# Hybrid layer: attention, RWKV recurrence with chunked inverse, convolutional feed-forward network

A Trainium2 kernel in Tile, and a series of changes to it. Each change is traced through the code, then its result is given.

Large products run on TensorE in float32r: `split` and `split_w` cut an operand into a high and a low part, and `gemm_g` adds three matmuls per 128-row slice before each `yield`. The RWKV part works on eight pairs in four groups: `key`, `receptance`, `value` and `decay` build scaled rows, `gram` multiplies them, `inverse` solves a triangular system, and `chain` walks the `NCH` = 8 chunks of `C` = 64 positions. `steps` interleaves a chain with a fill of projections and gates, while `later` files callbacks by unit, and `work`, `first` and `slow` queue pieces that `give` runs one after another. These queues fix only the order in which the code issues instructions. Tile derives semaphores from the tile accesses and gives a tile its slot at its first write.

## The inputs

The reference program's inputs, by name, type and shape:

~~~text
x: float32 [1, 512, 1024]
c: float32 [1, 1024]
w_ada: float32 [1, 1024, 6144]
b_ada: float32 [1, 6144]
norm1_w: float32 [1, 1024]
w_in: float32 [1, 1024, 10016]
b_gate: float32 [1, 2048]
mu_shift: float32 [1, 3360]
w0: float32 [1, 1024]
w2: float32 [1, 64, 1024]
a0: float32 [1, 1024]
a2: float32 [1, 64, 1024]
g2: float32 [1, 160, 1024]
k_k: float32 [1, 1024]
k_a: float32 [1, 1024]
r_k: float32 [1, 16, 64]
lnx_w: float32 [1, 1024]
lnx_b: float32 [1, 1024]
w_att_out: float32 [1, 512, 1024]
w_rwkv_out: float32 [1, 1024, 1024]
w_o: float32 [1, 1024, 1024]
norm2_w: float32 [1, 1024]
w_up: float32 [1, 1024, 5632]
conv_w: float32 [1, 3, 5632]
conv_b: float32 [1, 5632]
w_down: float32 [1, 2816, 1024]
norm_f_w: float32 [1024]
~~~

## The kernel

This version passes the check below. Parts that the changes do not touch are left out, as marked.

~~~python
import heapq
import math
from collections import deque
from contextlib import ExitStack
import concourse.bass as bass
import concourse.tile as tile
from concourse import mybir
from concourse._compat import with_exitstack
from concourse.masks import make_identity
F32 = mybir.dt.float32
F32R = mybir.dt.float32r
AF = mybir.ActivationFunctionType
ALU = mybir.AluOpType
AX = mybir.AxisListType
PSUM = bass.MemoryType.PSUM
DRAM = bass.MemoryType.DRAM
P = 128
S = 512
D = 1024
KD = D // P
NT = S // P
FF = 2816
NFF = FF // P
ATT_W = 512
ATT_IN = 4608
RW_IN = 3360
GATE0 = ATT_IN + RW_IN
C = 64
NCH = S // C
BIG = 1e30
RMS_EPS = 1e-6
GN_EPS = 64e-5
HALF_DECAY = 0.5 * math.exp(-0.5)
HN = 100
LOG = 0
UNIT, SMALL = 0.7, 0.8
GAP = ((2, 2, 2),) * 3 + ((2, 1, 2),)
class Layer:
    def __init__(self, ctx, tc, ins, out, dbg=None):
        self.ctx, self.tc, self.nc = ctx, tc, tc.nc
        self.out, self.dbg = out, dbg
        for k, v in ins.items():
            setattr(self, k, v)
        self.uid = 0
        self.unit, self.small, self.px_at = 0, [], 0
        self.line, self.slow, self.free = deque(), deque(), 0.0
    def n(self, s):
        self.uid += 1
        return f"{s}_{self.uid}"
    def dump(self, name, src):
        if self.dbg and name in self.dbg:
            self.nc.sync.dma_start(self.dbg[name], src)
    def mm(self, out, lhsT, rhs, start, stop):
        return self.nc.tensor.matmul(out, lhsT, rhs, start=start, stop=stop)
    def tr(self, out, in_, start=True, stop=True):
# ... lines 56 to 58 left out
        )
    def gemm(self, out, lh, rh, kt, first=True, last=True):
        for k in range(kt):
            ah, al = lh(k)
# ... lines 63 to 65 left out
            self.mm(out, al, bh, False, last and k == kt - 1)
    def gemm_ks(self, out, lh, rh, ks, kt):
        for k in ks:
            ah, al = lh(k)
# ... lines 70 to 73 left out
        return ins
    def gemm_g(self, out, lh, rh, kt):
        for k in range(kt):
            ah, al = lh(k)
            bh, bl = rh(k)
            self.mm(out, ah, bh, k == 0, False)
            self.mm(out, ah, bl, False, False)
            self.mm(out, al, bh, False, k == kt - 1)
            yield
    def later(self, units, fn):
        self.uid += 1
        heapq.heappush(self.small, (self.unit + units, self.uid, fn))
    def work(self, *items):
        self.line.extend(items)
    def first(self, us, fn):
        self.line.appendleft((us, fn))
    def took(self, us):
        self.free -= us
    def give(self, us):
        self.free = min(self.free + us, UNIT)
        while self.free > 0 and (self.line or self.slow):
            self.step(self.line or self.slow)
    def step(self, line):
        us, fn = line.popleft()
        self.free -= us
        fn()
# ... lines 100 to 126 left out
    def go(self, fill, units):
        for _ in range(units):
            if not next(fill, False):
                break
    def steps(self, fill, *gens):
        for g in gens:
            for n in g:
                self.give(SMALL)
                self.go(fill, n)
    def load_w(self, src, kt, n, pool=None, size=1024, **kw):
        raw = (pool or self.wp).tile([P, size], F32, name=self.n("raw"), **(dict(tag="raw", bufs=2) | kw))
        v = raw[:, : kt * n].rearrange("p (k f) -> p k f", k=kt)
        self.nc.sync.dma_start(v, src.rearrange("(k p) f -> p k f", p=P))
        return v
    def split_w(self, raw, lo_eng=None, pool=None, tag="w", **kw):
# ... lines 142 to 144 left out
        for x in ("hi", "lo"):
            t = (pool or self.wp).tile([P, size], F32R, tag=tag + x, name=self.n(tag + x), **kw)
# ... lines 147 to 151 left out
    def wcol(self, src, kt, lo_eng=None):
        return self.split_w(self.load_w(src, kt, src.shape[1]), lo_eng)
    def consts(self):
        nc, ctx, tc = self.nc, self.ctx, self.tc
        self.cp = cp = ctx.enter_context(tc.tile_pool(name="cp", bufs=1))
        self.dr = ctx.enter_context(tc.tile_pool(name="dr", bufs=1, space=DRAM))
        self.ident = cp.tile([P, P], F32, name="ident")
        make_identity(nc, self.ident)
        self.ones = cp.tile([P, 1], F32, name="ones")
        nc.gpsimd.memset(self.ones, 1.0)
        self.mhalf = cp.tile([P, 1], F32, name="mhalf")
        nc.gpsimd.memset(self.mhalf, -0.5)
        self.cols = cp.tile([P, 4, P], F32, name="cols")
        self.col = {}
        mk = self.mask = cp.tile([P, 2, P], F32, name="mask")
# ... lines 167 to 180 left out
        self.cen = hmat(cp.tile([P, P], F32, name="cen"), -1.0 / 64)
        nc.gpsimd.tensor_tensor(self.cen, self.cen, self.ident, op=ALU.add)
        self.bones = cp.tile([P, P], F32R, name="bones")
        nc.vector.tensor_copy(self.bones, hmat(self.cols[:, 1, :], 1.0))
        self.sel2 = cp.tile([P, 2], F32, name="sel2")
# ... lines 186 to 188 left out
    def vec_cols(self, b, items, pr, pp, q):
        nc = self.nc
        rows = pr.tile([P, P], F32, name=f"rows{b}", tag=f"rows{b}")
# ... lines 192 to 205 left out
    def vec_rest(self, pr, pp):
# ... lines 207 to 215 left out
        def scaled(name, m, a):
            s = self.col[name]
            t = cp.tile([P, s.shape[1]], F32, name=self.n(name))
            nc.vector.tensor_scalar(t, s, m, a, op0=ALU.mult, op1=ALU.add)
            return t
# ... lines 221 to 229 left out
    def rstd(self, pool, src, n):
        nc = self.nc
        ss = pool.tile([P, 1], F32, tag="ss", name=self.n("ss"))
        jk = pool.tile([P, n], F32, tag="xn", name=self.n("jk"))
        nc.scalar.activation(jk, src, AF.Square, accum_out=ss)
        return self.rstd_of(pool, ss, n)
    def rstd_of(self, pool, ss, n):
        nc = self.nc
        v = pool.tile([P, 1], F32, tag="vv", name=self.n("vv"))
# ... lines 239 to 242 left out
        r = pool.tile([P, 1], F32, tag="rs", name=self.n("rs"))
        nc.gpsimd.tensor_tensor(r, v, self.mhalf, op=ALU.pow)
        return r
    def ada_step(self, acc, k, part, pool, **kw):
        nc = self.nc
        w = acc.shape[1]
        raw = pool.tile([P, w], F32, tag="araw", name=self.n("araw"), **kw)
# ... lines 250 to 255 left out
    def ada_cols(self, ps, acc, name, part):
# ... lines 257 to 259 left out
        t = self.cp.tile([P, nj], F32, name=name)
# ... lines 261 to 263 left out
    def ada_rest(self, accp, psp):
        nc = self.nc
        res = {}
        for part, name in ((2, "gt1"), (3, "sh2"), (4, "sc2"), (5, "gt2")):
            acc = accp.tile([P, D], F32, tag="acc", name=self.n("acc"))
# ... lines 269 to 274 left out
            else:
                row = accp.tile([1, D], F32, tag="row", name=self.n("row"), bufs=1)
# ... lines 277 to 282 left out
                d = self.dr.tile([1, D], F32, name=name + "_d")
# ... lines 284 to 286 left out
        self.g2c = self.cp.tile([P, KD], F32, name="g2c")
# ... lines 288 to 290 left out
    def norm_T(self, xn, n, hi, lo, g, b, pool, psp):
        nc = self.nc
        for kq in range(0, KD, 4):
# ... lines 294 to 296 left out
            for k in range(kq, kq + 4):
                t = pool.tile([P, P], F32, tag="hf", name=self.n("hf"))
# ... lines 299 to 305 left out
    def start(self, ctx):
        nc, tc = self.nc, self.tc
        self.hhi = self.hp.tile([P, KD, S], F32R, name="hhi")
        self.hlo = self.hp.tile([P, KD, S], F32R, name="hlo")
        ek = self.ek = ctx.enter_context(tc.tile_pool(name="ek", bufs=1, reuse_waits="tile"))
        es = ExitStack()
        st = es.enter_context(tc.tile_pool(name="st", bufs=2, side="right", reuse_waits="tile"))
        i_es = ExitStack()
        sx = i_es.enter_context(tc.tile_pool(name="sx", bufs=2, side="right", reuse_waits="tile"))
        sp = es.enter_context(tc.tile_pool(name="stps", bufs=2, space=PSUM, reuse_waits="tile"))
        psp = lambda s: sp.tile([P, 512], F32, tag="sp", name=self.n(s))
        self.vec_cols(0, [("c", self.c[0], 8), ("b_ada", self.b_ada[0], 48), ("norm1_w", self.norm1_w[0], 8)],
                      st, psp, nc.sync)
        xt = [sx.tile([P, D], F32, name=f"xt{i}", bufs=1) for i in range(NT)]
# ... lines 320 to 322 left out
        self.raws = [ek.tile([P, 2, 512], F32, tag="raw", name=self.n("raw"), bufs=4) for _ in range(4)]
        def ada_half(part, hf):
            acc = st.tile([P, 512], F32, tag="acc", name=self.n("acc"), bufs=4)
# ... lines 326 to 343 left out
        def scale(hf):
            sc = self.ada_cols(self.mmp("ada"), acc[hf][0], f"sc1{hf}", D + hf * 512)
            last = self.last_mm
            g = self.cp.tile([P, 4], F32, name=f"g1c{hf}")
# ... lines 348 to 351 left out
        def scaled(hf):
            for k in range(4 * hf, 4 * hf + 4):
                nc.scalar.activation(self.hhi[:, k, :], xnT[k], AF.Copy, scale=g1[k])
                nc.scalar.activation(xnT[k], xnT[k], AF.Copy, scale=g1[k])
                nc.gpsimd.tensor_tensor(self.hlo[:, k, :], xnT[k], self.hhi[:, k, :], op=ALU.subtract)
        def rows(k):
            if k % 2 == 0:
                w.append([self.wp.tile([P, 2, 512], F32R, tag="w" + x, name=self.n("w" + x)) for x in ("hi", "lo")])
            raw, wh, wl = [t[:, k % 2] for t in (self.raws[k // 2], *w[-1])]
            nc.scalar.copy(wh, raw)
            nc.gpsimd.tensor_tensor(wl, raw, wh, op=ALU.subtract)
# ... lines 363 to 369 left out
        def turn(k):
            ps = psp("tr")
            for i in range(NT):
                self.tr(ps[:, i * P : (i + 1) * P], xt[i][:, k * P : (k + 1) * P], i == 0, i == NT - 1)
            t = st.tile([P, S], F32, tag=f"xnT{k}", name=self.n("xnT"), bufs=1)
            nc.scalar.copy(t, ps)
            xnT.append(t)
        xnT = []
        pms = [sp.tile([P, 512], F32, tag=f"early{e}", name=self.n("early"), bufs=1) for e in range(4)]
# ... lines 379 to 413 left out
        for part in range(2):
            self.early.append(ek.tile([P, 2, S], F32, name=f"early{part}"))
# ... lines 416 to 422 left out
    def start_rest(self, pb):
        nc = self.nc
        ek, sh = self.ek, self.sh1
        for e in range(4):
            raw = [self.raws[k // 2][:, k % 2, e * P : e * P + P] for k in range(KD)]
            t = ek.tile([P, P], F32, tag="esum", name=self.n("esum"), bufs=4)
# ... lines 429 to 432 left out
        bias = self.cp.tile([P, 4], F32, name="ebias")
# ... lines 434 to 438 left out
    def hT(self, k):
        return self.hhi[:, k, :], self.hlo[:, k, :]
    def attention(self, tick):
        nc, tc = self.nc, self.tc
        self.att_d = self.dr.tile([P, 4, S], F32, name="att_d")
        st_d = [self.dr.tile([S, 16], F32, name=f"st_d{i}") for i in range(2)]
        with ExitStack() as es:
            ap = es.enter_context(tc.tile_pool(name="ap", bufs=1, reuse_waits="tile"))
            wk = es.enter_context(tc.tile_pool(name="awk", bufs=2, reuse_waits="tile"))
            ps = es.enter_context(tc.tile_pool(name="aps", bufs=2, space=PSUM, reuse_waits="tile"))
            m0 = ap.tile([P, 256], F32, name="m0")
            m12 = ap.tile([P, 256], F32, name="m12")
# ... lines 451 to 458 left out
            res = ap.tile([P, 4], F32, name="res")
# ... lines 460 to 463 left out
            o = [ap.tile([P, 4, ATT_W], F32, name="o0")]
            stt = [ap.tile([P, 4, 2, 8], F32, name=f"stat{i}") for i in range(2)]
            def proj_T(g, part, hf, perm):
                t = wk.tile([P, 2, S], F32, tag=f"qk{part}{g}", name=self.n("qk"), bufs=1)
# ... lines 468 to 481 left out
            def proj_V(hf):
                t = wk.tile([P, 4, 256], F32, tag="v0", name=self.n("v"), bufs=2)
                raw = [self.load_w(self.w_in[0][q * 512 : q * 512 + 512, 1024 + hf * 256 :][:, :256], 4, 256, self.ek,
                                   tag="wvraw", bufs=2) for q in range(2)]
                hi, lo = [self.ek.tile([P, 2048], F32R, tag="wv" + x, name=self.n("wv"), bufs=1).rearrange(
# ... lines 487 to 503 left out
            def proj_V12(hf):
                t = wk.tile([P, 4, 512], F32, tag="v12", name=self.n("v12"), bufs=1)
                hi = [self.ek.tile([P, 2, 512], F32R, tag="raw", name=self.n("wvhi"), bufs=4) for _ in range(4)]
                lo4 = [self.ek.tile([P, 2048], F32R, tag="wv" + x, name=self.n("wvlo"), bufs=1).rearrange(
                    "p (k f) -> p k f", f=512) for x in ("hi", "lo")]
                lo = [lo4[c // 2][:, 2 * (c % 2) : 2 * (c % 2) + 2] for c in range(4)]
                for c in range(4):
                    raw = self.ek.tile([P, 2, 512], F32, tag="wvraw", name=self.n("wvraw"), bufs=2)
# ... lines 512 to 529 left out
            def attend(gi, hf, blocks, mask, V, order=[(n, (0, 1)) for n in range(4)]):
                for n, tiles in order:
                    po = ps.tile([P, 256], F32, tag="po", name=self.n("po"))
                    for i in tiles:
                        pt = ps.tile([P, 2, 256], F32, tag="pt", name=self.n("pt"))
                        width = None
                        for h in range(2):
# ... lines 537 to 539 left out
                            sc = ps.tile([P, 256], F32, tag="sc", name=self.n("sc"))
                            for j, (q, kk, col) in enumerate(prods):
                                self.mm(sc[:, col : col + kk.shape[1]], q, kk, j == 0, j == len(prods) - 1)
                            sm = wk.tile([P, 256], F32, tag="sm", name=self.n("sm"))
# ... lines 544 to 547 left out
                            pr = wk.tile([P, 256], F32, tag="pr", name=self.n("pr"))
# ... lines 549 to 553 left out
                        pts = wk.tile([P, 2, 256], F32, tag="pts", name=self.n("pts"))
# ... lines 555 to 576 left out
            def room(x):
                n = self.n("pk")
                hd = lambda t: [t[:, h] for h in range(2)]
                if x == 0:
                    return [hd(wk.tile([P, 2, S], F32R, tag=t, name=n + t, bufs=1)) for t in ("qk02", "qk12", "v12")]
                if x == 1:
                    o = ap.tile([P, 2, 2, S], F32R, tag="o1", name=n)
                    return [[o[:, y, h] for h in range(2)] for y in range(2)] + [
                        [wk.tile([P, S], F32R, tag="attT", name=n + f"a{h}") for h in range(2)]]
                return [hd(self.ek.tile([P, 2, S], F32R, tag="raw", name=n + str(y), bufs=4)) for y in range(3)]
# ... lines 587 to 592 left out
            self.start_rest(ps.tile([P, 256], F32, tag="po", name=self.n("bias")))
            for hf in (1, 0):
                q, k, v = qkv[hf]
                if hf == 0:
                    for i in range(2):
                        pks[0, i] = pack(q, k, i, room(2 - i))
                def blk0(i, h, rows, n):
                    lo = max(0, n - 1) * P
                    w = (n + 1) * P - lo
# ... lines 602 to 608 left out
            o.append(ap.tile([P, 4, ATT_W], F32, tag="o1", name="o1"))
            for hf in range(2):
# ... lines 611 to 613 left out
                if hf == 0:
                    self.vec_rest(ap, lambda s: ps.tile([P, 512], F32, tag="pt", name=self.n(s)))
                def blk12(i, h, rows, n):
                    sl = slice(n * P, (n + 1) * P)
                    return [(q1[rows, i, sl], k1[rows, i, sl], 0), (q2[rows, i, sl], k2[rows, i, sl], P)], 0, 256
# ... lines 619 to 621 left out
            oth = [ap.tile([P, 4, 2, 8], F32, name=f"oth{i}") for i in range(2)]
# ... lines 623 to 627 left out
            for gi in range(2):
                a, b = stt[gi], oth[gi]
                t = lambda s: ap.tile([P, 4, 8], F32, name=f"{s}{gi}")
# ... lines 631 to 645 left out
            for i in range(4):
                pa = ps.tile([P, S], F32, tag="pt", name=self.n("pa"))
# ... lines 648 to 651 left out
                t = wk.tile([P, S], F32, tag="attT", name=self.n("attT"))
                nc.scalar.copy(t, pa)
                nc.sync.dma_start(self.att_d[:, i, :], t)
        self.dump("att", self.att_d)
    def shift(self, ps, mu, omu, out, rows=P):
        nc = self.nc
        t = self.shbuf[self.shi % len(self.shbuf)]
# ... lines 659 to 663 left out
    def rwkv(self, tail):
        nc, tc = self.nc, self.tc
        es = self.rw_ctx = ExitStack()
        rp = self.rp = es.enter_context(tc.tile_pool(name="rp", bufs=1, reuse_waits="tile"))
        self.cw = es.enter_context(tc.tile_pool(name="cw", bufs=2, reuse_waits="tile"))
        gpool = lambda es, g: es.enter_context(tc.tile_pool(name=f"gp{g}", bufs=4, reuse_waits="tile"))
        gp1 = gpool(es, 1)
        self.cps = es.enter_context(tc.tile_pool(name="cps", bufs=1, space=PSUM, reuse_waits="tile"))
        self.y_d = self.dr.tile([P, KD, S], F32, name="y_d")
        self.mbd = [rp.tile([P, P], F32, name=f"mbd{i}") for i in range(4)]
        self.lw = rp.tile([P, S], F32R, name="lw")
        self.la = rp.tile([P, S], F32R, name="la")
        self.sg0h = rp.tile([P, S], F32R, name="sg0h")
        self.sg0l = rp.tile([P, S], F32R, name="sg0l")
        self.sg1 = rp.tile([96, S], F32R, name="sg1")
        self.ip = es.enter_context(tc.tile_pool(name="ip", bufs=1, reuse_waits="tile"))
# ... lines 680 to 682 left out
        self.half = self.ip.tile([P, 2], F32, name="half")
        nc.vector.tensor_reduce(self.half, self.ident.rearrange("p (q s y) -> p s q y", q=4, s=2), axis=AX.XY,
                                op=ALU.add)
        pre = ExitStack()
        self.pp = rp = pre.enter_context(tc.tile_pool(name="pp", bufs=1, reuse_waits="tile"))
        self.pps = pre.enter_context(tc.tile_pool(name="pps", bufs=1, space=PSUM, reuse_waits="tile"))
        self.shbuf = [rp.tile([P, S + 1], F32, name="sh0")]
        self.shi = 0
        for t in self.shbuf:
            nc.vector.memset(t[:, 0:1], 0.0)
        self.one0 = rp.tile([P, NCH, C + 1], F32, name="one0")
        nc.gpsimd.memset(self.one0, 1.0)
        nc.gpsimd.memset(self.one0[:, :, 0:1], 0.0)
        self.l2l = rp.tile([P, 2, P], F32R, name="l2l")
# ... lines 697 to 721 left out
        T = mybir.EngineType
# ... lines 723 to 739 left out
    def psx(self, s):
        return self.pps.tile([P, 512], F32, tag="px", name=self.n(s), bufs=2)
    def rcol(self, c0, n):
        return self.wcol(self.w_in[0][:, c0 : c0 + n], KD, lo_eng=self.nc.vector)
    def lora(self):
# ... lines 745 to 747 left out
        def rates(w):
            pm = self.mmp("lw")
            yield from self.gemm_g(pm, lambda k: (w[0][:, k, :], w[1][:, k, :]), self.hT, KD)
            t = pp.tile([P, S], F32, tag="k", name=self.n("lt"), bufs=2)
# ... lines 752 to 760 left out
        def gate(w, n, mu, omu):
            pm = self.mmp("lg") if n == P else self.cps.tile([P, 512], F32, tag="t", name=self.n("lg"))
            yield from self.gemm_g(pm[:n, :], lambda k: (w[0][:, k, :], w[1][:, k, :]), self.hT, KD)
            t = pp.tile([P, S], F32, tag="km", name=self.n("lt"))
            t = t[:n, :]
            def parts():
                if n == P:
                    self.split(t, self.sg0h, self.sg0l)
                else:
                    nc.scalar.copy(self.sg1[:32, :], t)
                    nc.scalar.copy(self.sg1[64:96, :], t)
                    nc.vector.tensor_tensor(self.sg1[32:64, :], t, self.sg1[:32, :], op=ALU.subtract)
            def half():
                nc.scalar.activation(t, t, AF.Tanh, scale=0.5)
                nc.vector.tensor_scalar(t, t, 0.5, 0.5, op0=ALU.mult, op1=ALU.add)
            self.work((0.75, lambda: self.shift(pm, mu, omu, t, rows=n)), (0.5, half), (0.7, parts))
# ... lines 777 to 780 left out
    def early_gate(self, m):
        def body(w):
            t = yield from self.gate(m, lambda: self.pp.tile([P, S], F32, tag="km", name=self.n("gs")), self.mmp, w)
            d = self.dr.tile([P, S], F32, name=f"gate_d{m}")
            self.nc.scalar.dma_start(d, t)
            self.gd[m] = d
        return 0, lambda: self.gate_w(m), body
    def decay_go(self):
        self.decay_free = True
        if self.decay_next:
            fn, self.decay_next = self.decay_next, None
            fn()
    def pair(self, g, i):
# ... lines 794 to 797 left out
        t512 = lambda s, pool=pp, **kw: pool.tile([P, S], F32, tag=s, name=self.n(s), **kw)
        c8 = lambda a: a.rearrange("p (t e j) -> p t e j", e=2, j=C)
        fl = lambda a: a.rearrange("p c j -> p (c j)")
        half = lambda s, f: [gp.tile([P] + f, F32, tag=s, name=self.n(s)) for q in range(2)]
        d = self.prs[g][i]
        d["m"] = m
        def proj(x, nm, w):
            pm = self.mmp(nm)
            yield from self.gemm_g(pm, lambda k: (w[0][:, k, :], w[1][:, k, :]), self.hT, KD)
            return pm
        def shifted(pm, x, out):
            self.shift(pm, self.col["mu"][:, x * 8 + m : x * 8 + m + 1], self.omu[:, x * 8 + m : x * 8 + m + 1], out)
        def halves(t, x):
            f = t.rearrange("p (t e) n -> p t (e n)", e=2)
            if x == 0:
                f = f.rearrange("p t (a b) -> p t a b", b=64)
                return f[:, :, 0:4:3, :]
            return f[:, :, 64:192].rearrange("p t (e j) -> p t e j", e=2)
        def decay():
# ... lines 817 to 822 left out
            def prods():
# ... lines 824 to 829 left out
                cs = pp.tile([P, NCH, C + 1], F32, tag="cs", name=self.n("cs"))
# ... lines 831 to 843 left out
            def exps(cs):
                ein = t512("ein")
                nc.scalar.activation(ein.rearrange("p (c j) -> p c j", j=C), cs[:, :, 1:], AF.Exp, scale=HALF_DECAY)
                nc.scalar.activation(cs, cs, AF.Exp, scale=-HALF_DECAY)
                d["pc"] = pc = gp.tile([P, NCH], F32, tag="pc", name=self.n("pc"))
                nc.gpsimd.tensor_copy(pc, cs[:, :, C])
                d["pin"] = cs[:, :, 1:].rearrange("p (t e) j -> p t e j", e=2)
                d["pex"] = cs[:, :, :C].rearrange("p (t e) j -> p t e j", e=2)
                d["ein"] = ein
                self.first(0.7, lambda: mul(d["fb"], d["fb"], ein))
                self.work(*lines)
            self.decay_next = lambda: self.first(0.6, low)
            if self.decay_free:
                self.decay_go()
        def weights(x, low=False):
            def w():
                if low:
                    l2 = pp.tile([P, 2, P], F32, tag="l2", name=self.n("l2"))
# ... lines 862 to 864 left out
                    d["l2"] = l2, pp.tile([P, 2, P], F32R, tag="l2h", name=self.n("l2h"))
# ... lines 866 to 870 left out
        lines = d["lines"] = []
        def work(*todo):
            if "ein" in d:
                self.work(*todo)
            else:
                lines.extend(todo)
        def key(w):
            d["ar"] = gp.tile([P, NCH, P], F32, tag="ar", name=self.n("ar"), bufs=2)
            d["bkt"] = half("bkt", [4, P])
            pm = yield from proj(1, "k", w)
            def shift_k():
                k = d["k"] = t512("k", bufs=2)
                shifted(pm, 1, k)
                d["kk2"] = t512("kk2")
                nc.scalar.activation(d["kk2"], k, AF.Square, scale=ch(self.col["k_k"]))
                self.later(2, norm)
            def a_row():
                nc.vector.scalar_tensor_tensor(halves(d["ar"], 1), c8(d["k"]), ch(self.kkn), d["pex"],
                                               op0=ALU.mult, op1=ALU.mult)
            def k_row():
                d["bk"] = pp.tile([P, NCH, P], F32, tag="bk", name=self.n("bk"))
                mul(halves(d["bk"], 0), c8(d["fk"]), c8(d["ein"]))
            def b_row():
                mul(halves(d["bk"], 1), c8(d["k"]), c8(d["fb"]))
                self.later(2, lambda: turn(0))
                self.later(4, lambda: turn(1))
            def turn(q):
                pt = self.psx("pt")
                for cc in range(4):
                    self.tr(pt[:, cc * P : (cc + 1) * P], d["bk"][:, 4 * q + cc, :], cc == 0, cc == 3)
                nc.scalar.copy(fl(d["bkt"][q]), pt)
            def norm():
                pn = self.psx("pn")
                for t in range(4):
                    self.mm(pn[:, 2 * t : 2 * t + 2], d["kk2"][:, t * P : (t + 1) * P], self.sel2, t == 0, t == 3)
                if i == 0:
                    self.sqs[g] = gp.tile([P, 16], F32, tag="sq", name=self.n("sq"), bufs=1)
                for x in range(2):
                    nc.scalar.copy(self.sqs[g][64 - 64 * x : 128 - 64 * x, 8 * i : 8 * i + 8],
                                   pn[64 * x : 64 * x + 64, :8])
            work((0.75, shift_k), (0.7, a_row), (0.7, lambda: mul(d["fk"], d["k"], d["fk"])),
                 (0.7, k_row), (0.7, b_row))
        def receptance(w):
            pm = yield from proj(0, "r", w)
            if i == 0:
                self.gts[g] = gp.tile([P, 2, 16, P], F32, tag="gt", name=self.n("gt"), bufs=1)
            d["gt"] = gt = self.gts[g][:, :, 8 * i : 8 * i + 8, :]
            def shift_r():
                d["r"] = t512("k", bufs=2)
                shifted(pm, 0, d["r"])
            def r_row():
                mul(halves(d["ar"], 0), c8(d["r"]), d["pin"])
                self.later(2, lambda: gram(0))
                self.later(4, lambda: gram(1))
            def r_k():
                rkp = t512("kk2")
                d["rk"] = rh, rl = [pp.tile([P, S], F32R, tag=x, name=self.n(x)) for x in ("rh", "rl")]
                nc.vector.scalar_tensor_tensor(rkp, d["r"], ch(self.col["r_k"]), d["fk"], op0=ALU.mult, op1=ALU.mult)
                nc.scalar.copy(rh, rkp)
                self.decay_go()
                self.first(0.7, lambda: nc.vector.tensor_tensor(rl, rkp, rh, op=ALU.subtract))
            def gram(q):
                pg = [self.psx(f"pg{h}") for h in range(2)]
                for cc in range(4):
                    col = (cc % 2) * 2 + cc // 2
                    for h in range(2):
                        rows = slice(64 * h, 64 * h + 64)
                        self.mm(pg[h][:, col * P : (col + 1) * P], d["bk"][rows, 4 * q + cc, :],
                                d["ar"][rows, 4 * q + cc, :], cc == 0, cc == 3)
                for h in range(2):
                    nc.vector.tensor_tensor(
                        gt[:, :, 4 * q + h : 4 * q + h + 3 : 2, :], pg[h].rearrange("p (e c n) -> p e c n", e=2, c=2),
                        self.mask.unsqueeze(2).to_broadcast([P, 2, 2, P]), op=ALU.mult)
                self.took(1.4)
                if i == 1 and q == 1:
                    self.made.add(g)
                    self.later(2, self.start_inverse)
            work((0.75, shift_r), (0.7, r_row), (0.75, r_k))
        def value(w):
            pm = yield from proj(2, "v", w)
            d["v"] = v = gp.tile([P, S], F32, tag="v", name=self.n("v"), bufs=2)
            def bonus():
# ... lines 953 to 958 left out
                d["bvd"] = self.dr.tile([P, S], F32, name=f"bv{m}")
                nc.gpsimd.dma_start(d["bvd"], bv)
            def made():
                shifted(pm, 2, v)
                self.later(2, bonus)
# ... lines 964 to 973 left out
        def blk(e, b, b2):
            x0 = 64 if e == 0 else 0
            return gt[x0 + 32 * b : x0 + 32 * b + 32, e, :, x0 + 32 * b2 : x0 + 32 * b2 + 32]
        return blk, [(e, b, (64 if e == 0 else 0) + 32 * b) for b in range(2) for e in range(2)]
    def inverse(self, g):
        nc, pp = self.nc, self.ip
        blk, quads = self.blocks(g)
        rn = pp.tile([P, 32], F32, tag="rn", name=self.n("rn"))
        sq = pp.tile([P, 2, 16], F32, tag="sq2", name=self.n("sq2"))
        ld = pp.tile([P, 16, 32], F32, tag="lr", name=self.n("ld"))
        lt = pp.tile([P, 32, 32], F32, tag="lt", name=self.n("lt"))
# ... lines 985 to 992 left out
        def turned():
            nc.vector.transpose(lt.rearrange("p j i -> p i j"),
                                ld.rearrange("p y i -> p i y").unsqueeze(2).to_broadcast([P, 32, 2, 16]))
        def scaled():
            nc.vector.tensor_tensor(lt, lt, rn.unsqueeze(2).to_broadcast([P, 32, 32]), op=ALU.mult)
            f = lt.rearrange("p a b -> p (a b)")
            nc.vector.memset(f[:, ::33], 1.0)
            sup = pp.tile([P, 14], F32, tag="sup", name=self.n("sup"))
            nc.vector.tensor_copy(sup, f[:, 100::66])
            nc.vector.memset(f[:, 100::66], 0.0)
            both = pp.tile([P, 512 + 784], F32, tag="lr", name=self.n("tt"))
            t = both[:, :512].rearrange("p (a b) -> p a b", b=32)
            tmp = lambda *n: both[:, 512 : 512 + math.prod(n)]
            nc.gpsimd.memset(t, 0.0)
            d = t.rearrange("p a b -> p (a b)")
            for x in range(2):
                nc.gpsimd.tensor_scalar(d[:, x : x + 34 * 15 + 1 : 34], rn[:, x::2],
                                        self.half[:, x : x + 1], 0.0, op0=ALU.mult, op1=ALU.add)
            def step(j):
                n0 = (j + 1) // 2
                sh = [P, 16 - n0, 32 - j]
                x = tmp(*sh[1:]).rearrange("p (n i) -> p n i", i=32 - j)
                nc.vector.tensor_tensor(x, t[:, n0:, j:], lt[:, j, j:].unsqueeze(1).to_broadcast(sh), op=ALU.mult)
                nc.vector.tensor_reduce(t[:, n0:, j], x, axis=AX.X, op=ALU.add)
            def two(j):
                n0 = j // 2
                sh = [P, 16 - n0, 2, 32 - j]
                x = tmp(*sh[1:]).rearrange("p (n c i) -> p n c i", c=2, i=32 - j)
                nc.vector.tensor_tensor(x, t[:, n0:, j:].unsqueeze(2).to_broadcast(sh),
                                        lt[:, j - 1 : j + 1, j:].unsqueeze(1).to_broadcast(sh), op=ALU.mult)
                nc.vector.tensor_reduce(t[:, n0:, j - 1 : j + 1], x, axis=AX.X, op=ALU.add)
                nc.vector.scalar_tensor_tensor(t[:, n0:, j - 1], t[:, n0:, j], sup[:, j // 2 - 2 : j // 2 - 1],
                                               t[:, n0:, j - 1], op0=ALU.mult, op1=ALU.add)
            cost = lambda n, j: n * (16 - (j + 1) // 2) * (32 - j) / 480
            self.slow.extend(
                [(0.55 + cost(2, j), lambda j=j: two(j)) for j in range(30, 2, -2)]
                + [(0.35 + cost(1, j), lambda j=j: step(j)) for j in range(2, -1, -1)]
                + [(1.1, lambda: rows(t, tmp(16, 32).rearrange("p (a b) -> p a b", b=32), lt[:, :16]))])
        def rows(t, tc, t11):
            nc.vector.transpose(tc.rearrange("p a b -> p (a b)").rearrange("p (z y n s) -> p z n s y", z=1, s=2, n=16)[:, 0], t)
            nc.vector.transpose(t11, tc)
            self.took(0.7)
            self.invs[g] = tc, t11
        self.slow.extend([(0, norms), (0.4, recip), (2.1, turned), (1.3, scaled)])
    def back(self, g):
        nc = self.nc
# ... lines 1039 to 1045 left out
        pe = self.cps.tile([P, 512], F32, tag="t", name=self.n("pe"))
# ... lines 1047 to 1065 left out
    def chain(self, g):
        nc, cw = self.nc, self.cw
        prs = self.prs[g]
        ps = lambda s, **kw: self.cps.tile([P, 512], F32, tag=s, name=self.n(s), **kw)
        mbd = [self.mbd[2 * (g % 2) + i] for i in range(2)]
        yts = [cw.tile([P, 256], F32, tag=f"yt{t}", name=self.n("yt"), bufs=1) for t in range(4)]
# ... lines 1072 to 1076 left out
        def values(c):
            for i in range(2):
                self.mm(u[:, i * P : (i + 1) * P], prs[i]["v"][:, c * C : (c + 2) * C], self.cen, i == 0, i == 1)
            for x in range(2):
                uv = cw.tile([P, 256], F32, tag="uv", name=self.n("uv"), bufs=3)
                nc.scalar.copy(uv[64 * x : 64 * x + 64, :], u[64 * x : 64 * x + 64, :])
                uvs[c + x] = uv
        def norm(t):
            y4 = yts[t].rearrange("p (h e) -> p h e", e=64)
            st = lambda s: cw.tile([P, 4], F32, tag=s, name=self.n(s))
            var, rs = st("var"), st("rs")
            sq = cw.tile([P, 4, 64], F32, tag="sq", name=self.n("sq"), bufs=1)
            nc.scalar.activation(sq, y4, AF.Square, scale=0.125)
            nc.vector.tensor_reduce(var, sq, axis=AX.X, op=ALU.add)
            nc.gpsimd.tensor_scalar(var, var, 1.0, GN_EPS, op0=ALU.mult, op1=ALU.add)
            nc.gpsimd.tensor_tensor(rs, var, self.mhalf.to_broadcast([P, 4]), op=ALU.pow)
            nc.gpsimd.tensor_tensor(y4, y4, rs.unsqueeze(2).to_broadcast([P, 4, 64]), op=ALU.mult)
        def gate_w(i):
            m = prs[i]["m"]
            g2 = cw.tile([P, 2, P], F32, tag="g2", name=self.n("g2"), bufs=1)
            nc.sync.dma_start(g2[:, 0, :], self.g2[0][:P, m * P : (m + 1) * P])
            for q in range(3):
                nc.sync.dma_start(g2[32 * q : 32 * q + 32, 1, :], self.g2[0][P:, m * P : (m + 1) * P])
            g2h = cw.tile([P, 2, P], F32R, tag="g2h", name=self.n("g2h"), bufs=1)
            g2l = cw.tile([P, P], F32R, tag="g2l", name=self.n("g2l"), bufs=1)
            self.split(g2[:, 0, :], g2h[:, 0, :], g2l)
            nc.scalar.copy(g2h[:96, 1, :], g2[:96, 1, :])
            nc.gpsimd.tensor_tensor(g2h[64:96, 1, :], g2[64:96, 1, :], g2h[64:96, 1, :], op=ALU.subtract)
            return g2h, g2l
        def gate(i):
            g2h, g2l = g2[i]
            pg = ps("t")
            self.mm(pg, g2h[:, 0, :], self.sg0h, True, False)
            self.mm(pg, g2h[:, 0, :], self.sg0l, False, False)
            self.mm(pg, g2l, self.sg0h, False, False)
            self.mm(pg, g2h[:96, 1, :], self.sg1, False, True)
            gg[i] = cw.tile([P, S], F32, tag="gg", name=self.n("gg"), bufs=2)
            nc.scalar.copy(gg[i], pg)
        def turn(i):
            m = prs[i]["m"]
            py = ps("t")
            for t in range(4):
                self.tr(py[:, t * P : (t + 1) * P], yts[t][:, i * P : (i + 1) * P], t == 0, t == 3)
            y = ys[i] = cw.tile([P, S], F32, tag="y", name=self.n("y"), bufs=2)
            nc.sync.dma_start(y, prs[i]["bvd"])
            nc.vector.scalar_tensor_tensor(y, py, self.col["lnx_w"][:, m : m + 1], y,
                                           op0=ALU.mult, op1=ALU.add)
            self.took(0.75)
            self.work((0.75, lambda: out(i)))
        def out(i):
            m = prs[i]["m"]
            nc.vector.scalar_tensor_tensor(ys[i], ys[i], self.col["lnx_b"][:, m : m + 1], gg[i],
                                           op0=ALU.add, op1=ALU.mult)
            if g < 2:
                nc.sync.dma_start(self.y_d[:, m, :], ys[i])
            else:
                self.split(ys[i], self.yhi[:, m, :], self.ylo[:, m, :])
# ... lines 1134 to 1136 left out
        for c in range(NCH):
            e, q, cp = c % 2, c // 4, (c % 4) // 2
            r0, x0 = (0, 64) if e == 0 else (64, 0)
            R, X = slice(r0, r0 + 64), slice(x0, x0 + 64)
# ... lines 1141 to 1148 left out
            xs = cw.tile([P, 256], F32, tag="xs", name=self.n("xs"), bufs=1)
            nc.scalar.copy(xs[X, :], xy[X, :256])
            if 0 < c < NCH - 1:
                mp = cw.tile([P, 2, P], F32, tag="mp", name=self.n("mp"), bufs=1)
# ... lines 1153 to 1174 left out
            if e:
                self.work((0.42, lambda t=c // 2: norm(t)))
            if c in (0, NCH // 2):
                i = c // (NCH // 2)
                g2[i] = gate_w(i)
                self.later(8, lambda i=i: gate(i))
            if c == NCH - 1:
                def rest():
                    for i in range(2):
                        self.later(6 + 3 * i, lambda i=i: turn(i))
                self.work((0, rest))
            yield 1
            if e and c < NCH - 1:
                values(c + 1)
            yield GAP[g][2] - 1
    def split(self, src, hi, lo):
        self.nc.scalar.copy(hi, src)
        self.nc.vector.tensor_tensor(lo, src, hi, op=ALU.subtract)
    def gate_w(self, m):
        return self.wcol(self.w_in[0][:, GATE0 + m * P : GATE0 + (m + 1) * P], KD)
    def gate(self, m, room, psp, w):
        pg = psp("pg")
        yield from self.gemm_g(pg, lambda k: (w[0][:, k, :], w[1][:, k, :]), self.hT, KD)
        t = room()
        self.nc.scalar.activation(t, pg, AF.Tanh, bias=self.bgh[:, m : m + 1], scale=0.5)
        return t
    def gates(self):
        self.p = {}
        def tile_of(m):
            t = self.p[m] = self.pp2.tile([P, S], F32, name=f"gate{m}", tag=f"gate{m}")
            return t
        def body(m, w):
            if 0 not in self.p:
                self.nc.sync.dma_start(tile_of(0), self.gd.pop(0))
            yield from self.gate(m, lambda: tile_of(m), self.psb, w)
        return [(3, lambda m=m: self.gate_w(m), lambda w, m=m: body(m, w)) for m in range(1, KD)]
    def early_gates(self, pool):
        self.tr_ = [pool.tile([P, S], F32, name=f"gate{m}", tag=f"gate{m}") for m in range(KD, 2 * KD)]
        for t, (_, d) in zip(self.tr_, sorted(self.gd.items())):
            self.nc.sync.dma_start(t, d)
    def loads(self, gens, ahead=2):
# ... lines 1216 to 1218 left out
        def take():
# ... lines 1220 to 1222 left out
            there.extend(fn for fn in [next(parts, None)] if fn)
        def later():
            if there:
                take()
                self.later(2, later)
        def upto(n):
            while self.taken < n:
                take()
        self.later(4, later)
        self.upto = upto
    def load_parts(self, src, hi, lo, pool):
        for k in range(4):
            t = pool.tile([P, S], F32, tag="ld", name=self.n("ld"), bufs=2)
            self.nc.sync.dma_start(t, src[:, k, :])
            yield lambda t=t, k=k: self.split(t, hi[:, k, :], lo[:, k, :])
    def att_load(self, pool, lp):
        self.ahi = pool.tile([P, 4, S], F32R, name="ahi", tag="ahi")
        self.alo = pool.tile([P, 4, S], F32R, name="alo", tag="alo")
        return self.load_parts(self.att_d, self.ahi, self.alo, lp)
    def att_out(self):
        def body(m, w):
            self.upto(4)
            pa = self.psb("pa")
            yield from self.gemm_g(pa, lambda k: (w[0][:, k, :], w[1][:, k, :]),
                                   lambda k: (self.ahi[:, k, :], self.alo[:, k, :]), 4)
            self.nc.vector.scalar_tensor_tensor(self.p[m], self.p[m], 1.0, pa, op0=ALU.add, op1=ALU.mult)
        return [(4, lambda m=m: self.wcol(self.w_att_out[0][:, m * P : (m + 1) * P], 4),
                 lambda w, m=m: body(m, w)) for m in range(KD)]
    def load_y(self, pool):
        self.yhi = pool.tile([P, KD, S], F32R, name="yhi", tag="yhi")
        self.ylo = pool.tile([P, KD, S], F32R, name="ylo", tag="ylo")
        return self.load_parts(self.y_d, self.yhi, self.ylo, pool)
    def rwkv_prod(self, w, pr, ks):
        yk = lambda k: (self.yhi[:, k, :], self.ylo[:, k, :])
        return self.gemm_ks(pr, lambda k: (w[0][:, k, :], w[1][:, k, :]), yk, ks, KD)
    def rwkv_w(self, m):
        return self.wcol(self.w_rwkv_out[0][:, m * P : (m + 1) * P], KD)
    def rwkv_ahead(self):
        self.ahead = []
        def body(w):
            self.upto(8)
            pr = self.mmp("pr")
            self.ahead.append((w, pr))
            for k in range(KD - 2):
                self.rwkv_prod(w, pr, [k])
                yield
        return [(4, lambda m=m: self.rwkv_w(m), body) for m in range(2)]
    def rwkv_out(self, mpool, wpool, psp):
        nc = self.nc
        self.mhi = mpool.tile([P, KD, S], F32R, name="mhi", tag="mhi")
        self.mlo = mpool.tile([P, KD, S], F32R, name="mlo", tag="mlo")
# ... lines 1274 to 1276 left out
        for m in range(KD):
# ... lines 1278 to 1287 left out
            self.load_wo(wpool, m)
    def tok_gemm(self, pt, n, xk, w, ks, kt, halves=(0, 1)):
        sl = slice(n * P, (n + 1) * P)
        for k in ks:
# ... lines 1292 to 1299 left out
    def row_w(self, src, k, **kw):
        hi, lo = self.split_w(self.load_w(src[k * P : (k + 1) * P, :], 1, D), **kw)
        return hi[:, 0, :], lo[:, 0, :]
    def load_wo(self, pool, k):
        hl = []
        for x in ("hi", "lo"):
            hl.append(pool.tile([P, D], F32R, name=f"wo{x}{k}", tag=f"wo{x}{k}"))
# ... lines 1307 to 1309 left out
    def mix_out(self, xp, hp2, tp, psx, psn):
        nc = self.nc
        self.h2hi = hp2.tile([P, KD, S], F32R, name="h2hi", tag="h2hi")
        self.h2lo = hp2.tile([P, KD, S], F32R, name="h2lo", tag="h2lo")
        g1 = xp.tile([P, D], F32, name="gt1b", tag="gb")
        nc.sync.dma_start(g1, self.ada2["gt1"].to_broadcast([P, D]))
        self.x1 = []
        for n in range(NT):
            x1 = xp.tile([P, D], F32, name=f"x1_{n}", tag=f"x1_{n}")
# ... lines 1319 to 1322 left out
            t = tp.tile([P, D], F32, name=self.n("xo"), tag="xn")
            xn = tp.tile([P, D], F32, tag="xn", name=self.n("xn"))
            ss = tp.tile([P, 2], F32, tag="ss2", name=self.n("ss"))
# ... lines 1326 to 1352 left out
    def up_w(self, z, f, **kw):
        m = z * NFF + f
        return self.split_w(self.load_w(self.w_up[0][:, m * P : (m + 1) * P], KD, P), **kw)
# ... lines 1356 to 1367 left out
    def ffn_up(self, fp, up, psx):
        nc = self.nc
        self.fhi = fp.tile([P, NFF, S], F32R, name="fhi", tag="fhi")
        self.flo = fp.tile([P, NFF, S], F32R, name="flo", tag="flo")
        cw = [self.col[f"cw{j}"] for j in range(3)]
        def conv(z, f, pu):
            ch = lambda a: a[:, z * NFF + f : z * NFF + f + 1]
            u = up.tile([P, S], F32, name=self.n("u"), tag=f"u{z}", bufs=2)
# ... lines 1376 to 1389 left out
    def ffn_down(self, xp, op, psx):
        nc = self.nc
        g2 = xp.tile([P, D], F32, name="gt2b", tag="gb")
        nc.sync.dma_start(g2, self.ada2["gt2"].to_broadcast([P, D]))
        nf = op.tile([P, D], F32, name="nf", tag="nf", bufs=1)
# ... lines 1395 to 1406 left out
        def finish(n, u, ss):
            v = op.tile([P, 1], F32, tag="vv", name=self.n("vv"))
            nc.gpsimd.tensor_tensor(v, ss[:, 0:1], ss[:, 1:2], op=ALU.add)
            nc.gpsimd.tensor_scalar(v, v, 1.0 / D, RMS_EPS, op0=ALU.mult, op1=ALU.add)
            rs = op.tile([P, 1], F32, tag="rs", name=self.n("rs"))
# ... lines 1412 to 1419 left out
        for n in range(NT):
            t = op.tile([P, D], F32, name=self.n("xo"), tag="xo")
            u = op.tile([P, D], F32, name=self.n("uo"), tag="uo", bufs=4)
            ss = op.tile([P, 2], F32, name=self.n("ss"), tag="ss2")
            for hf in range(2):
# ... lines 1425 to 1428 left out
                jk = op.tile([P, 512], F32, name=self.n("jk"), tag="jk")
# ... lines 1430 to 1436 left out
def hybrid_layer_kernel(ctx, tc, out, *args, dbg=None):
    ins = dict(zip(_INS, args))
    L = Layer(ctx, tc, ins, out, dbg)
    pool = lambda name, bufs=1, **kw: tc.tile_pool(name=name, bufs=bufs, reuse_waits="tile", **kw)
    L.consts()
    L.wp = ctx.enter_context(pool("wp", 2))
    def psum(es, name, bufs, **kw):
        p = es.enter_context(pool(name, bufs, space=PSUM, **kw))
        return lambda s: p.tile([P, 512], F32, tag=name, name=L.n(s))
# ... lines 1446 to 1496 left out
_INS = ['x', 'c', 'w_ada', 'b_ada', 'norm1_w', 'w_in', 'b_gate', 'mu_shift', 'w0', 'w2', 'a0', 'a2', 'g2',
        'k_k', 'k_a', 'r_k', 'lnx_w', 'lnx_b', 'w_att_out', 'w_rwkv_out', 'w_o', 'norm2_w', 'w_up',
        'conv_w', 'conv_b', 'w_down', 'norm_f_w']
_OUTS = [((1, 512, 1024), 'float32')]
def kernel(**inputs):
# ... lines 1502 to 1508 left out
    for name in _INS:
        a = _np.ascontiguousarray(inputs[name])
        arrays[f"in_{name}_dram"] = a
        args.append(nc.dram_tensor(f"in_{name}_dram", a.shape, _mybir.dt.from_np(a.dtype), kind="ExternalInput").ap())
    outs = []
    for i, (shape, dtype) in enumerate(_OUTS):
        dt = _mybir.dt.from_np(_np.dtype(dtype))
        outs.append(nc.dram_tensor(f"out_{i}_dram", shape, dt, kind="ExternalOutput").ap())
# ... lines 1517 to 1521 left out
~~~

## The check

Each version is built for the chip and then run in the instruction-level simulator with its race detector on. The run must end, and the outputs must be finite and agree with the reference within bounds. A version can fail by a data race (a PSUM bank conflict among them), a semaphore race, a deadlock, NaN or inf, wrong values, a read of memory that it has not written, or a refusal by the build. The simulator fills memory that was never written with NaN and refuses most reads of bytes that still belong to an earlier tile. Tile gives a tile its slot at its first write; tiles of one tag take their slots in the order in which the code first writes them, while other ready work may be reordered; a deadlock over slots is found when the kernel is built.

## Change 1, to the kernel above

~~~diff
--- before.py
+++ after.py
@@ -850,7 +850,6 @@
                 d["pin"] = cs[:, :, 1:].rearrange("p (t e) j -> p t e j", e=2)
                 d["pex"] = cs[:, :, :C].rearrange("p (t e) j -> p t e j", e=2)
                 d["ein"] = ein
-                self.first(0.7, lambda: mul(d["fb"], d["fb"], ein))
                 self.work(*lines)
             self.decay_next = lambda: self.first(0.6, low)
             if self.decay_free:
@@ -889,7 +888,7 @@
                                                op0=ALU.mult, op1=ALU.mult)
             def k_row():
                 d["bk"] = pp.tile([P, NCH, P], F32, tag="bk", name=self.n("bk"))
-                mul(halves(d["bk"], 0), c8(d["fk"]), c8(d["ein"]))
+                mul(halves(d["bk"], 0), c8(d["k"]), c8(d["fk"]))
             def b_row():
                 mul(halves(d["bk"], 1), c8(d["k"]), c8(d["fb"]))
                 self.later(2, lambda: turn(0))
@@ -908,7 +907,7 @@
                 for x in range(2):
                     nc.scalar.copy(self.sqs[g][64 - 64 * x : 128 - 64 * x, 8 * i : 8 * i + 8],
                                    pn[64 * x : 64 * x + 64, :8])
-            work((0.75, shift_k), (0.7, a_row), (0.7, lambda: mul(d["fk"], d["k"], d["fk"])),
+            work((0.75, shift_k), (0.7, a_row), (0.7, lambda: mul(d["k"], d["k"], d["ein"])),
                  (0.7, k_row), (0.7, b_row))
         def receptance(w):
             pm = yield from proj(0, "r", w)
@@ -922,13 +921,14 @@
                 mul(halves(d["ar"], 0), c8(d["r"]), d["pin"])
                 self.later(2, lambda: gram(0))
                 self.later(4, lambda: gram(1))
+                self.decay_go()
             def r_k():
                 rkp = t512("kk2")
                 d["rk"] = rh, rl = [pp.tile([P, S], F32R, tag=x, name=self.n(x)) for x in ("rh", "rl")]
-                nc.vector.scalar_tensor_tensor(rkp, d["r"], ch(self.col["r_k"]), d["fk"], op0=ALU.mult, op1=ALU.mult)
-                nc.scalar.copy(rh, rkp)
-                self.decay_go()
-                self.first(0.7, lambda: nc.vector.tensor_tensor(rl, rkp, rh, op=ALU.subtract))
+                mul(c8(rkp), halves(d["ar"], 0), halves(d["bk"], 0))
+                nc.scalar.activation(rh, rkp, AF.Copy, scale=ch(self.col["r_k"]))
+                self.first(0.7, lambda: nc.vector.scalar_tensor_tensor(
+                    rl, rkp, ch(self.col["r_k"]), rh, op0=ALU.mult, op1=ALU.subtract))
             def gram(q):
                 pg = [self.psx(f"pg{h}") for h in range(2)]
                 for cc in range(4):
@@ -995,14 +995,9 @@
                                 ld.rearrange("p y i -> p i y").unsqueeze(2).to_broadcast([P, 32, 2, 16]))
         def scaled():
             nc.vector.tensor_tensor(lt, lt, rn.unsqueeze(2).to_broadcast([P, 32, 32]), op=ALU.mult)
-            f = lt.rearrange("p a b -> p (a b)")
-            nc.vector.memset(f[:, ::33], 1.0)
-            sup = pp.tile([P, 14], F32, tag="sup", name=self.n("sup"))
-            nc.vector.tensor_copy(sup, f[:, 100::66])
-            nc.vector.memset(f[:, 100::66], 0.0)
-            both = pp.tile([P, 512 + 784], F32, tag="lr", name=self.n("tt"))
-            t = both[:, :512].rearrange("p (a b) -> p a b", b=32)
-            tmp = lambda *n: both[:, 512 : 512 + math.prod(n)]
+            nc.vector.memset(lt.rearrange("p a b -> p (a b)")[:, ::33], 1.0)
+            both = pp.tile([P, 2, 16, 32], F32, tag="lr", name=self.n("tt"))
+            t, tmp = both[:, 0], both[:, 1]
             nc.gpsimd.memset(t, 0.0)
             d = t.rearrange("p a b -> p (a b)")
             for x in range(2):
@@ -1011,23 +1006,12 @@
             def step(j):
                 n0 = (j + 1) // 2
                 sh = [P, 16 - n0, 32 - j]
-                x = tmp(*sh[1:]).rearrange("p (n i) -> p n i", i=32 - j)
-                nc.vector.tensor_tensor(x, t[:, n0:, j:], lt[:, j, j:].unsqueeze(1).to_broadcast(sh), op=ALU.mult)
-                nc.vector.tensor_reduce(t[:, n0:, j], x, axis=AX.X, op=ALU.add)
-            def two(j):
-                n0 = j // 2
-                sh = [P, 16 - n0, 2, 32 - j]
-                x = tmp(*sh[1:]).rearrange("p (n c i) -> p n c i", c=2, i=32 - j)
-                nc.vector.tensor_tensor(x, t[:, n0:, j:].unsqueeze(2).to_broadcast(sh),
-                                        lt[:, j - 1 : j + 1, j:].unsqueeze(1).to_broadcast(sh), op=ALU.mult)
-                nc.vector.tensor_reduce(t[:, n0:, j - 1 : j + 1], x, axis=AX.X, op=ALU.add)
-                nc.vector.scalar_tensor_tensor(t[:, n0:, j - 1], t[:, n0:, j], sup[:, j // 2 - 2 : j // 2 - 1],
-                                               t[:, n0:, j - 1], op0=ALU.mult, op1=ALU.add)
-            cost = lambda n, j: n * (16 - (j + 1) // 2) * (32 - j) / 480
-            self.slow.extend(
-                [(0.55 + cost(2, j), lambda j=j: two(j)) for j in range(30, 2, -2)]
-                + [(0.35 + cost(1, j), lambda j=j: step(j)) for j in range(2, -1, -1)]
-                + [(1.1, lambda: rows(t, tmp(16, 32).rearrange("p (a b) -> p a b", b=32), lt[:, :16]))])
+                nc.vector.tensor_tensor(tmp[:, n0:, j:], t[:, n0:, j:], lt[:, j, j:].unsqueeze(1).to_broadcast(sh),
+                                        op=ALU.mult)
+                nc.vector.tensor_reduce(t[:, n0:, j], tmp[:, n0:, j:], axis=AX.X, op=ALU.add)
+            self.slow.extend((
+                [(0.35 + (16 - (j + 1) // 2) * (32 - j) / 480, lambda j=j: step(j)) for j in range(30, -1, -1)]
+                + [(1.1, lambda: rows(t, tmp, lt[:, :16]))]))
         def rows(t, tc, t11):
             nc.vector.transpose(tc.rearrange("p a b -> p (a b)").rearrange("p (z y n s) -> p z n s y", z=1, s=2, n=16)[:, 0], t)
             nc.vector.transpose(t11, tc)
~~~

The change scales `d["k"]` by `ein` in place instead of `d["fb"]`, rebuilds `rkp` from `d["ar"]` and `d["bk"]`, calls `decay_go` in `r_row`, and solves the inverse one column per `step`. Two things are to be checked: whether the factors `pin` and `ein` cancel in `rkp` and enter `d["bk"]` once, and whether each `step(j)` reads only finished columns of `t`.

`key` queues five items in one line that `step` pops from the left. `shift_k` squares `d["k"]` into `d["kk2"]` and `a_row` reads it before `mul(d["k"], d["k"], d["ein"])` runs. `k_row` then writes k·ein·fk and `b_row` k·ein·fb, and `fb` is no longer scaled, so each half of `d["bk"]` holds `ein` once. `r_row` writes r·pin. Both exponentials come from `cs[:, :, 1:]`, with scales `HALF_DECAY` and `-HALF_DECAY`, so `rkp` is r·k·fk, and `r_k` enters through `scale` and through `ALU.mult`. `decay_go` follows the last read of `pin`; `r_k` needs only `ar` and `bk`.

`step(j)` runs for j = 30 down to 0, in queue order. It reads `t[:, n0:, j:]`: column 31 holds only its initial diagonal, columns j+1 to 30 are finished, and column j still has its start value, weighted by the 1.0 written at `[:, ::33]`. The product goes to `tmp`, and the reduction reads only `tmp`. For odd j the last skipped row group holds row j, whose diagonal is already final. Both places hold.

Verdict: it passes the check.

Result: the version passed the check.

## Change 2, on top of change 1

~~~diff
--- before.py
+++ after.py
@@ -850,6 +850,7 @@
                 d["pin"] = cs[:, :, 1:].rearrange("p (t e) j -> p t e j", e=2)
                 d["pex"] = cs[:, :, :C].rearrange("p (t e) j -> p t e j", e=2)
                 d["ein"] = ein
+                self.first(0.7, lambda: mul(d["fb"], d["fb"], ein))
                 self.work(*lines)
             self.decay_next = lambda: self.first(0.6, low)
             if self.decay_free:
~~~

The change queues, at the head of the line in `exps`, an in-place multiplication of `d["fb"]` by `ein`, while `d["k"]` is still multiplied by `ein` before `k_row`. Two things are to be checked: whether half 1 of `d["bk"]`, written in `b_row`, carries `ein` exactly once, and whether `d["fb"]` is complete before the queued multiplication reads it.

In the version it starts from, `key` queues `mul(d["k"], d["k"], d["ein"])` ahead of `k_row` and `b_row`. `b_row` then writes `d["k"]` times `d["fb"]` to half 1 of `d["bk"]`. With the added item `d["fb"]` also carries `ein`, so half 1 holds k·fb·ein², while half 0 holds k·fk·ein.

The added item stands in `exps` where the kernel above has it: `first` puts it at the head, and `self.work(*lines)` appends the readers behind it. `d["fb"]` is therefore complete when it is read, and only the power of `ein` is wrong.

In `gram` one `ein` meets `pin` or `pex` and leaves only the decay between two positions; the other stays as exp(0.303·cs), and `cs` runs on over the 64 positions of a chunk. These blocks feed `lt`, where 31 calls of `step` multiply finished columns again and again. Compounded 31 times, a factor of 17.5, that is `cs` near 9.4, passes float32's 3.4e38. `norm` also squares `yts[t]`, which is formed from these blocks.

Verdict: it produces NaN or inf.

Result: the version produced NaN or inf.

~~~text
NonfiniteError: dt.float32@yt_1284_6871_set:[[256, 128], [1, 256]]_acted has 3384 nonfinite elements, 10.3271484375%
~~~

## Change 3, on top of change 1

~~~diff
--- before.py
+++ after.py
@@ -888,7 +888,7 @@
                                                op0=ALU.mult, op1=ALU.mult)
             def k_row():
                 d["bk"] = pp.tile([P, NCH, P], F32, tag="bk", name=self.n("bk"))
-                mul(halves(d["bk"], 0), c8(d["k"]), c8(d["fk"]))
+                mul(halves(d["bk"], 0), c8(d["fk"]), c8(d["ein"]))
             def b_row():
                 mul(halves(d["bk"], 1), c8(d["k"]), c8(d["fb"]))
                 self.later(2, lambda: turn(0))
~~~

The change makes `k_row` form half 0 of `d["bk"]` from `d["fk"]` and `d["ein"]` instead of from `d["k"]` and `d["fk"]`. Two things are to be checked: whether half 0 of `d["bk"]` holds the product of the key, `d["fk"]` and `ein`, each once, and whether the `ein` slot still belongs to the same pair when `k_row` reads it.

In the version it starts from, the third item of `key` is `mul(d["k"], d["k"], d["ein"])`. It scales the key in place and leaves `d["fk"]` as `decay` made it; no item multiplies the key into `d["fk"]` any more. The changed `k_row` writes `d["fk"]` times `d["ein"]`. Half 0 of `d["bk"]` thus holds fk·ein, and the key itself is missing from the product. Half 1 is still k·ein·fb.

The tile `ein` has one slot in `pp`. The next pair's `exps` is reached only through `decay_go`, which `r_row` calls, as `decay` does once `decay_free` is set, and `r_row` stands behind `k_row` because `key` queues its items before `receptance` does. Tile also holds the slot until every reader of the old tile is done. The slot still belongs to this pair, so that place holds.

The missing factor reaches every use of half 0. `r_k` forms r·pin·fk·ein, which is r·fk instead of r·k·fk; `gram` multiplies the same rows with `d["ar"]`, and `turn` copies them into `d["bkt"]`. Receptance, recurrence and bonus use half 0 without the key, and the output is finite but far from the reference.

Verdict: it gives wrong values.

Result: the version gave wrong values.

~~~text
output 0 (1, 512, 1024): relative error 1.415e+00 (under 2e-2 is asked for); farthest at (0, 478, 638): -6.710092544555664 for 9.001286506652832
~~~
